# A change to a kernel

A Trainium2 kernel in raw Bass. Each change is traced through the code before it is run; then its result is given, and at the end why.

## The inputs

From the reference program:

~~~python
D_MODEL = 1024
BATCH = 1
SEQ = 256
DEPTH = 2
N_MEM = 256
N_MIXERS = 2
N_CONV_LAYERS = (DEPTH + 1) // 2
N_NSA_LAYERS = DEPTH // 2
CONV_WIDTH = 3
NSA_HEADS = 16
NSA_HEAD_DIM = D_MODEL // NSA_HEADS
NSA_KV_GROUPS = 4
NSA_HPG = NSA_HEADS // NSA_KV_GROUPS
CMP_BLOCK = 32
CMP_STRIDE = 16
CMP_HIDDEN = 2 * NSA_HEAD_DIM
SEL_BLOCK = 64
SEL_TOPK = 16
SEL_FORCE = 1.0e4
WINDOW = 512
Q_BLOCK = 128
XATTN_HEADS = 4
XATTN_HEAD_DIM = 128
XATTN_WIDTH = XATTN_HEADS * XATTN_HEAD_DIM
MIX_WIDTH = D_MODEL + XATTN_WIDTH
CONV_IN_WIDTH = 3 * D_MODEL + XATTN_WIDTH
NSA_IN_WIDTH = (NSA_HEADS * NSA_HEAD_DIM + 6 * NSA_KV_GROUPS * NSA_HEAD_DIM
                + 3 * NSA_HEADS + XATTN_WIDTH)
FFN_HIDDEN = ((8 * D_MODEL + 3 * 256 - 1) // (3 * 256)) * 256
REL_BUCKETS = 32
REL_MAX_DIST = 128
RMS_EPS = 1e-6
NEG = -1e30
kernel_name = "hybrid_shortconv_nsa_interleaved"
_drawn_inputs = setup_inputs
def setup_inputs(seed: int = 0) -> dict:
    key = jax.random.key(seed)
    ks = jax.random.split(key, 24)
    nrm = lambda k, shape, fan_in: jax.random.normal(k, shape, jnp.float32) * (fan_in ** -0.5)
    gain = lambda k, shape: 1.0 + 0.1 * jax.random.normal(k, shape, jnp.float32)
    return {
        "x": jax.random.normal(ks[0], (BATCH, SEQ, D_MODEL), jnp.float32),
        "mem": jax.random.normal(ks[1], (BATCH, N_MEM, D_MODEL), jnp.float32),
        "norm_mix_g": gain(ks[2], (DEPTH, D_MODEL)),
        "norm_mem_g": gain(ks[3], (DEPTH, D_MODEL)),
        "norm_ffn_g": gain(ks[4], (DEPTH, D_MODEL)),
        "norm_final_g": gain(ks[5], (D_MODEL,)),
        "w_in_conv": nrm(ks[6], (N_CONV_LAYERS, D_MODEL, CONV_IN_WIDTH), D_MODEL),
        "conv_w": nrm(ks[7], (N_CONV_LAYERS, CONV_WIDTH, D_MODEL), CONV_WIDTH),
        "w_in_nsa": nrm(ks[8], (N_NSA_LAYERS, D_MODEL, NSA_IN_WIDTH), D_MODEL),
        "cmp_pos_k": 0.1 * jax.random.normal(ks[9], (N_NSA_LAYERS, CMP_BLOCK, NSA_HEAD_DIM), jnp.float32),
        "cmp_w1_k": nrm(ks[10], (N_NSA_LAYERS, CMP_BLOCK * NSA_HEAD_DIM, CMP_HIDDEN), CMP_BLOCK * NSA_HEAD_DIM),
        "cmp_w2_k": nrm(ks[11], (N_NSA_LAYERS, CMP_HIDDEN, NSA_HEAD_DIM), CMP_HIDDEN),
        "cmp_pos_v": 0.1 * jax.random.normal(ks[12], (N_NSA_LAYERS, CMP_BLOCK, NSA_HEAD_DIM), jnp.float32),
        "cmp_w1_v": nrm(ks[13], (N_NSA_LAYERS, CMP_BLOCK * NSA_HEAD_DIM, CMP_HIDDEN), CMP_BLOCK * NSA_HEAD_DIM),
        "cmp_w2_v": nrm(ks[14], (N_NSA_LAYERS, CMP_HIDDEN, NSA_HEAD_DIM), CMP_HIDDEN),
        "rel_bias": 0.5 * jax.random.normal(ks[15], (REL_BUCKETS, NSA_HEADS), jnp.float32),
        "w_mem_kv": nrm(ks[16], (DEPTH, D_MODEL, 2 * XATTN_WIDTH), D_MODEL),
        "w_out": nrm(ks[17], (DEPTH, MIX_WIDTH, D_MODEL), MIX_WIDTH),
        "w_ffn_in": nrm(ks[18], (DEPTH, D_MODEL, 2 * FFN_HIDDEN), D_MODEL),
        "w_ffn_out": nrm(ks[19], (DEPTH, FFN_HIDDEN, D_MODEL), FFN_HIDDEN),
    }
def setup_inputs(seed=0):
    import zlib
    import numpy as np
    out = dict(_drawn_inputs(seed))
    spreads = {}
    factors = {'norm_mem_g': 5.544,
     'cmp_pos_k': 64.0,
     'cmp_pos_v': 3.762,
     'cmp_w1_k': 4.014,
     'cmp_w2_k': 3.787,
     'rel_bias': 2.959}
    for name, (base, spread) in spreads.items():
        noise = np.random.default_rng([zlib.crc32(name.encode()), seed]).standard_normal(out[name].shape)
        drawn = base * np.exp(spread * noise) if base else spread * noise
        out[name] = __import__('jax').numpy.asarray(drawn.astype(out[name].dtype))
    for name, factor in factors.items():
        out[name] = (out[name] * factor).astype(out[name].dtype)
    return out
~~~

## The kernel

This version passes the check below. Parts that the changes do not touch are left out, as marked.

~~~python
from contextlib import ExitStack
import numpy as np
import concourse.bass as bass
from concourse import mybir
ALU = mybir.AluOpType
ACT = mybir.ActivationFunctionType
AX_X = mybir.AxisListType.X
F32 = mybir.dt.float32
F32R = mybir.dt.float32r
P = 128
D, S, M = 1024, 256, 256
KT = D // P
TT = S // P
XH = 4
H, G, HPG, DK = 16, 4, 4, 64
MIXT = (D + XH * P) // P
FT = 2816 // P
CB, CS = 32, 16
NC = (S - CB) // CS + 1
BUCKETS = 32
CHUNK = 8 * P
RING = 6
RAW = RING // 2
AHEAD = 5
# ... lines 25 to 28 left out
SMALL = 16 * 6
# ... lines 30 to 35 left out
START, TOTAL = {}, 0
for _name, _count in PARTS:
    START[_name] = TOTAL
    TOTAL += _count
COUNT = dict(PARTS)
MEM_UNITS = [("mem", a, t) for a in range(XH) for t in range(TT)]
NSA_UNITS = [[("nsa", g, t, a) for t in range(TT) for a in range(HPG)] for g in range(G)]
UNITS = MEM_UNITS + NSA_UNITS[0] + NSA_UNITS[1] + MEM_UNITS + NSA_UNITS[2] + NSA_UNITS[3]
# ... lines 44 to 56 stand in the diff
    return [(n, BESIDE[layer].get(n - first, [])) for n in range(first, end + DRAIN)]
def is_unit(layer, n):
    return FIRST_UNIT[layer] <= n < FIRST_UNIT[layer + 1]
def makes_output(n):
    return UNITS[n][2] == TT - 1 if UNITS[n][0] == "mem" else UNITS[n][3] == HPG - 1
def outputs_before(n, kind=None):
    return sum(makes_output(m) and kind in (None, UNITS[m][0]) for m in range(n))
def values_through(n):
    return sum(UNITS[m][0] == "nsa" or makes_output(m) for m in range(n + 1))
def keys_of(n):
    return TT if UNITS[n][0] == "mem" else 2 * (UNITS[n][2] + 1)
def build(nc, stream, xT, memT, gains, conv_w, cmp_pos, cmp_w2, rel_bias, dist_fwd, ident, outT):
    table_dram = nc.dram_tensor("bias_by_distance", (H, 2 * S), F32, kind="Internal").ap()
    with ExitStack() as ctx:
        def sb(name, shape, dt=F32):
            return ctx.enter_context(nc.sbuf_tensor(name, shape, dt))
        def sem(name):
            return ctx.enter_context(nc.semaphore(name))
# ... lines 75 to 78 left out
        mem = sb("mem", [P, KT, M])
        n_hi = sb("n_hi", [P, KT, S], F32R)
        n_lo = sb("n_lo", [P, KT, S], F32R)
        mix_hi = sb("mix_hi", [P, MIXT, S], F32R)
        mix_lo = sb("mix_lo", [P, MIXT, S], F32R)
        m_hi, m_lo = mix_hi[:, 0:KT], mix_lo[:, 0:KT]
        sq_sum = sb("sq_sum", [P, 2, S])
        rms = sb("rms", [P, S])
        rstd = sb("rstd", [P, S])
        mem_rstd = sb("mem_rstd", [P, M])
        mem_rcol = sb("mem_rcol", [P, TT])
        normed = sb("normed", [P, 2, S])
        gain = sb("gain", [P, 7, KT])
        taps = sb("taps", [P, 3, KT])
        ones = sb("ones", [P, P])
        idt = sb("idt", [P, P])
        eps = sb("eps", [P, 1])
        tab = sb("tab", [BUCKETS + 1, H])
        bias = sb("bias", [P, H, S])
        bias_c = sb("bias_c", [P, TT, H, NC])
        pos = sb("pos", [P, 2, CS])
        w2 = sb("w2", [P, 2, P])
# ... lines 101 to 110 left out
        v_nat = sb("v_nat", [P, TT, 2, G, DK])
        gate = sb("gate", [P, TT, 3, H])
        c_sb = v_nat[:, 0].rearrange("p b g d -> p b (g d)")
        conv = v_nat[:, 1].rearrange("p b g d -> p b (g d)")
# ... lines 115 to 119 left out
        vc = sb("vc", [P, G, HPG * DK])
        lc = sb("lc", [P, H, NC])
        pc = sb("pc", [P, H, 32])
        pcT = sb("pcT", [P, G * TT, P])
        att = sb("att", [P, 3, 2, S])
        probT = sb("probT", [P, 2, 4, P])
        xprobT = sb("xprobT", [P, 2, TT, P])
        fwd = att[0:BUCKETS + 1, 1].rearrange("p b s -> p (b s)")
# ... lines 128 to 134 stand in the diff
        raw_loaded = [sem(f"raw_loaded{i}") for i in range(RAW)]
        hi_ready = sem("hi_ready")
        lo_ready = sem("lo_ready")
        chunk_done = sem("chunk_done")
# ... lines 139 to 141 left out
        small_loaded = sem("small_loaded")
        consts_set = sem("consts_set")
        table_ready = sem("table_ready")
        table_copied = sem("table_copied")
        table_stored = sem("table_stored")
        bias_loaded = sem("bias_loaded")
        dve_step = sem("dve_step")
        out_ready = sem("out_ready")
        out_stored = sem("out_stored")
        NORMS = ["mem0", "x0", "f0", "mem1", "x1", "f1", "end"]
        sq_ready = sem("sq_ready")
        sq_added = sem("sq_added")
        sum_ready = sem("sum_ready")
        rms_ready = sem("rms_ready")
        normed_ready = sem("normed_ready")
        n_hi_ready = sem("n_hi_ready")
        n_lo_ready = sem("n_lo_ready")
        bank_done = sem("bank_done")
        residual_added = sem("residual_added")
        rcol_ready = sem("rcol_ready")
        rcol_copied = sem("rcol_copied")
        mk_copied = sem("mk_copied")
        tile_copied = sem("tile_copied")
# ... lines 165 to 189 left out
        exp_ready = sem("exp_ready")
        prob_ready = sem("prob_ready")
# ... lines 192 to 199 stand in the diff
            return ap.bitcast(F32)
        SUMMED = ["mem0", "x0", "f0", "x1", "f1", "end"]
        ADDS = KT // 2
        def norm_source(name):
            return mem if name.startswith("mem") else h
        def cmp_bank(odd):
            return bank[2 + odd]
        def tile_target(part, j):
            if part.startswith("xq"):
                return xq[:, j], XSCALE
            if part == "q0":
# ... lines 211 to 216 stand in the diff
            sp.dma_start(gain[:], gains).then_inc(gain_loaded, 16)
            for i in range(2):
                half = slice(i * KT // 2, (i + 1) * KT // 2)
                sp.dma_start(mem[:, half], memT[:, half]).then_inc(mem_loaded[i], 16)
            def load(c, slot):
                sp.dma_start(raw[:, slot], stream[c]).then_inc(raw_loaded[slot], 16)
# ... lines 223 to 227 left out
            with sp.Fori(1, full) as i:
                for slot in range(RAW):
                    sp.wait_ge(lo_ready, i * RAW + (slot + 1 - RAW))
                    load(i * RAW + slot, slot)
# ... lines 232 to 234 left out
            for m in range(KT):
                sp.wait_ge(out_ready, m + 1)
                sp.dma_start(outT[:, m], mem[:, m]).then_inc(out_stored, 16)
# ... lines 238 to 255 stand in the diff
        @block.scalar
        def _(act):
            split = [0]
            def split_hi(c, slot, landed, may_wait=True):
                act.wait_ge(raw_loaded[slot % RAW], landed)
                if may_wait:
                    act.wait_ge(chunk_done, c - RING + 1)
                nc.scalar.copy(w_hi[:, slot], raw[:, slot % RAW]).then_inc(hi_ready, 1)
            def split_to(end):
                while split[0] < min(end, TOTAL):
                    c = split[0]
                    split_hi(c, c % RING, 16 * (c // RAW + 1), c >= RING)
                    split[0] += 1
# ... lines 269 to 274 left out
            def copy_tile(c, out, scale=1.0):
                act.wait_ge(chunk_done, c + 1)
                nc.scalar.mul(out, bank[tiles[0] % 2][:, 0:S], scale).then_inc(tile_copied, 1)
                tiles[0] += 1
# ... lines 279 to 282 left out
            def copy_rows(part, outs, factors=(1.0, 1.0)):
                split_to(START[part] + 4 + AHEAD)
                act.wait_ge(chunk_done, START[part] + 4)
                for t, out in enumerate(outs):
                    nc.scalar.mul(out, bank[t][:], factors[t]).then_inc(tile_copied, 1)
# ... lines 288 to 290 left out
            def gained(name):
                src, hi = (mem, m_hi) if name.startswith("mem") else (h, n_hi)
                act.wait_ge(gain_loaded, 16)
                for m in range(KT):
                    if name == "mem0":
                        act.wait_ge(mem_loaded[m // (KT // 2)], 16)
                    elif name != "mem1":
                        act.wait_ge(residual_added, KT // 2 * (SUMMED.index(name) - 2) + m // 2 + 1)
                    nc.scalar.mul(hi[:, m], src[:, m], gain[:, NORMS.index(name), m:m + 1]).then_inc(n_hi_ready, 1)
                    his[0] += 1
            def square(name):
                src, k = norm_source(name), SUMMED.index(name)
                for m in range(KT // 2):
# ... lines 304 to 310 left out
                        act.wait_ge(sq_added, ADDS * k + 1)
                    elif k:
                        act.wait_ge(sq_added, ADDS * (k - 1) + 2 + m)
                    nc.scalar.activation(sq[m % 2][:], src[:, 2 * m:2 * m + 2], ACT.Square).then_inc(sq_ready, 1)
            def root(name):
                act.wait_ge(sum_ready, SUMMED.index(name) + 1)
                act.wait_ge(consts_set, CONSTS)
                nc.scalar.activation(rms[:], bank[7][:, 0:S], ACT.Sqrt, bias=eps[:, 0:1],
                                     scale=1.0 / D).then_inc(rms_ready, 1)
            def norm_hi():
                for m in range(KT):
# ... lines 322 to 327 stand in the diff
                if u[0] == "mem":
                    nc.scalar.activation(att[:, k, 0], b[:, 0:M], ACT.Exp, bias=col[:, k, 0, 0:1],
# ... lines 330 to 332 left out
                for br in range(2):
                    ins = nc.scalar.activation(att[:, k, br, 0:keys], att[:, k, br, 0:keys], ACT.Exp,
                                               bias=col[:, k, 0, br:br + 1], accum_out=col[:, k, 2, br:br + 1])
                ins.then_inc(exp_ready, 1)
            def copy_turned(n):
                u = UNITS[n]
                act.wait_ge(turned, n + 1)
                if u[0] == "mem":
                    if u[2] == 0 and outputs_before(n, "mem"):
                        last = max(m for m in range(n) if UNITS[m][0] == "mem")
                        act.wait_ge(values_done, values_through(last))
                    out, blocks = xprobT[:, :, u[2]], TT
                else:
                    before = [m for m in range(n) if UNITS[m][0] == "nsa" and m % 2 == n % 2]
                    if before:
                        act.wait_ge(values_done, values_through(before[-1]))
                    blocks = keys_of(n)
                    out = probT[:, n % 2, 0:blocks]
                nc.scalar.copy(out, bank[6][:, 0:blocks * P].rearrange("p (b q) -> p b q", q=P)).then_inc(probT_ready, 1)
            def output_hi(n):
# ... lines 353 to 382 stand in the diff
                    act.wait_ge(gate_scaled, f + (layer * FT + 1))
                    nc.scalar.activation(silu[:, parity], silu[:, parity], ACT.Silu).then_inc(silu_ready, 1)
                def hidden_hi(f, parity):
                    act.wait_ge(hid_ready, f + (layer * FT + 1))
                    nc.scalar.copy(hid_hi[:, parity], hid[:, parity]).then_inc(hid_hi_ready, 1)
                gained(f"f{layer}")
                square(f"f{layer}")
                split_to(base + 1 + AHEAD)
# ... lines 391 to 409 left out
                for f in (FT - 2, FT - 1):
                    split_to(base + 3 * f + 1 + AHEAD)
                    gate_silu(f, f % 2)
                    hidden_hi(f, f % 2)
            gained("mem0")
            split_to(1)
            square("mem0")
            split_to(3)
# ... lines 418 to 424 stand in the diff
            act.wait_ge(rcol_ready, 1)
            nc.scalar.copy(mem_rcol[:], bank[6][:, 0:TT]).then_inc(rcol_copied, 1)
            act.wait_ge(rcol_copied, 1)
            mem_factors = [mem_rcol[:, t:t + 1] for t in range(TT)]
            copy_rows("mem_v0", [mv[:, t] for t in range(2)], mem_factors)
            copy_tiles("xq0", [tile_target("xq0", n) for n in range(XH)])
            split_to(START["conv"] + AHEAD)
            with act.Fori(0, KT // 2) as i:
                k = [0]
                for j in (0, 1):
                    split_loop(i, k, 2)
                    act.wait_ge(chunk_done, i * RING + (START["conv"] + 3 * j + 2))
                    nc.scalar.copy(c_sb[:, j], bank[j][:, 0:S]).then_inc(c_copied, 1)
                    split_loop(i, k, 1)
                    act.wait_ge(tok_ready, i * 2 + (j + 1))
                    nc.scalar.copy(mix_hi[:, bass.ds(i * 2 + j, 1)], conv[:, j:j + 1]).then_inc(tok_hi, 1)
# ... lines 441 to 450 left out
            for kv, (raws, w1, tiles_part) in enumerate((("cmp_k", "w1_k", "kq0"), ("cmp_v", "w1_v", "q0"))):
                split_to(START[raws] + 2 + AHEAD)
                act.wait_ge(blocks_ready, kv + 1)
                nc.scalar.copy(r_hi[:], r_raw[:]).then_inc(blocks_hi, 1)
                copy_tiles(tiles_part, [tile_target(tiles_part, j) for j in range(3)])
                split_to(START[w1] + 2 + AHEAD)
                act.wait_ge(chunk_done, START[w1] + 2)
                nc.scalar.activation(hmid[:, kv], bank[2][:, 0:G * NC], ACT.Silu).then_inc(hmid_ready, 1)
            split_to(START["gates"] + 1 + AHEAD)
            act.wait_ge(chunk_done, START["gates"] + 1)
# ... lines 461 to 469 left out
        def _(dve):
            split = [0]
            steps = [0]
            def link(ins):
                steps[0] += 1
                ins.then_inc(dve_step, 1)
                dve.wait_ge(dve_step, steps[0])
# ... lines 477 to 480 left out
            def split_to(end):
                while split[0] < min(end, TOTAL):
                    split_lo(split[0], split[0] % RING)
                    split[0] += 1
# ... lines 485 to 492 left out
            def add_residual(part, b):
                if b < 3:
                    dve.wait_ge(bank_done, residuals[0] // 4 * 3 + b + 1)
                else:
                    dve.wait_ge(chunk_done, START[part] + COUNT[part])
# ... lines 498 to 501 left out
            def gained_lo(name, m):
                src, hi, lo = (mem, m_hi, m_lo) if name.startswith("mem") else (h, n_hi, n_lo)
                dve.wait_ge(gain_loaded, 16)
                if name != "mem0" and name != "mem1":
                    dve.wait_ge(residual_added, KT // 2 * (SUMMED.index(name) - 2) + m // 2 + 1)
                dve.wait_ge(n_hi_ready, his[0] + 1)
                nc.vector.scalar_tensor_tensor(out=lo[:, m], in0=src[:, m],
                                               scalar=gain[:, NORMS.index(name), m:m + 1], in1=f32(hi[:, m]),
                                               op0=ALU.mult, op1=ALU.subtract).then_inc(n_lo_ready, 1)
                his[0] += 1
            def add_squares(name):
                k = SUMMED.index(name)
                dve.wait_ge(sq_ready, KT // 2 * k + 2)
                if k:
                    dve.wait_ge(sum_ready, k)
# ... lines 517 to 519 left out
                    dve.wait_ge(sq_added, ADDS * k + m - 1)
                    nc.vector.tensor_tensor(sq_sum[:], sq_sum[:], sq[m % 2][:], ALU.add).then_inc(sq_added, 1)
                dve.wait_ge(sq_added, ADDS * k + 3)
                nc.vector.tensor_tensor(sq_sum[:, 0], sq_sum[:, 0], sq_sum[:, 1], ALU.add).then_inc(sq_added, 1)
            def inverse(name):
                dve.wait_ge(rms_ready, SUMMED.index(name) + 1)
                link(nc.vector.reciprocal((mem_rstd if name == "mem0" else rstd)[:], rms[:]))
            def norm(name):
                gcol = NORMS.index(name)
                def low(m, n):
                    dve.wait_ge(n_hi_ready, his[0] + 1)
                    nc.vector.tensor_tensor(n_lo[:, m], normed[:, n % 2], f32(n_hi[:, m]), ALU.subtract)\
                        .then_inc(n_lo_ready, 1)
                    his[0] += 1
                for m in range(KT):
                    n = normed_tiles[0]
                    out, done = (mem[:, m], out_ready) if name == "end" else (normed[:, n % 2], normed_ready)
                    if name != "end" and n >= 2:
                        dve.wait_ge(n_lo_ready, his[0])
                    nc.vector.scalar_tensor_tensor(out=out, in0=h[:, m], scalar=gain[:, gcol, m:m + 1], in1=rstd[:],
# ... lines 540 to 545 stand in the diff
            def memory_keys(part, pair):
                dve.wait_ge(chunk_done, START[part] + 2 * pair + 2)
                nc.vector.tensor_tensor(mk[:, 2 * pair:2 * pair + 2], bank[4 + pair][:].rearrange("p (a m) -> p a m", a=2),
                                        mem_rstd[:, None].to_broadcast([P, 2, M]), ALU.mult).then_inc(mk_copied, 1)
            def largest(n):
                u, k, b = UNITS[n], n % 3, bank[4 + n % 2]
# ... lines 552 to 562 left out
            def scale(n):
# ... lines 564 to 570 left out
                keys, head = (u[2] + 1) * P, u[1] * HPG + u[3]
                link(nc.vector.reciprocal(col[:, k, 3], col[:, k, 2]))
                link(nc.vector.tensor_tensor(col[:, k, 4], col[:, k, 3], gate[:, u[2], 1:3, head], ALU.mult))
                for br in range(2):
# ... lines 575 to 598 stand in the diff
                    dve.wait_ge(pc_ready, pair)
                    dve.wait_ge(pcT_ready, pair)
                heads = slice(2 * HPG * pair, 2 * HPG * (pair + 1))
                lcs = lc[:].rearrange("p (t o a) c -> p t o (a c)", t=TT, o=2)
                biases = bias_c[:, :, heads].rearrange("p t (o a) c -> p t o (a c)", o=2)
                for odd in range(2):
                    ins = nc.vector.tensor_tensor(lcs[:, :, odd], cmp_bank(odd)[:, 0:TT * HPG * NC].rearrange(
# ... lines 606 to 612 left out
                link(nc.vector.reduce_sum(colc[:, 2], lc[:], AX_X))
                link(nc.vector.tensor_scalar(colc[:, 2], colc[:, 2], 1e-30, None, ALU.max))
                link(nc.vector.reciprocal(colc[:, 3], colc[:, 2]))
                scaled = colc[:, 3].rearrange("p (t h) -> p t h", t=TT)
                link(nc.vector.tensor_tensor(scaled, scaled, gate[:, :, 0, heads], ALU.mult))
                nc.vector.tensor_tensor(pc[:, :, 0:NC], lc[:], colc[:, 3, :, None].to_broadcast([P, H, NC]), ALU.mult)\
                    .then_inc(pc_ready, 1)
# ... lines 620 to 634 stand in the diff
                        elif what == "cmp_turn":
                            pair = which[0]
# ... lines 637 to 643 stand in the diff
                    dve.wait_ge(chunk_done, done)
                    if not (layer == 0 and isinstance(f, int) and f < 2):
                        dve.wait_ge(hid_lo_ready, f + (layer * FT - 1))
                    nc.vector.tensor_tensor(silu[:, parity], bank[4 + parity][:, 0:S], rstd[:], ALU.mult)\
                        .then_inc(gate_scaled, 1)
                    nc.vector.tensor_tensor(hid[:, parity], bank[4 + parity][:, S:2 * S], rstd[:], ALU.mult)\
# ... lines 650 to 660 left out
                name, part = f"f{layer}", f"out{layer}"
# ... lines 662 to 689 left out
                split[0] += FFN_LOOPS * RING
                for f in (FT - 2, FT - 1):
                    scale_gate_up(f, f % 2, base + 3 * f + 1)
                    split_to(base + 3 * f + 1 + AHEAD)
                    hidden(f, f % 2)
                    hidden_lo(f, f % 2)
# ... lines 696 to 703 stand in the diff
            add_squares("mem0")
            split_to(3)
            add_squares("x0")
# ... lines 707 to 716 stand in the diff
            with dve.Fori(0, KT // 2) as i:
                k = [0]
# ... lines 719 to 723 left out
                for j in (0, 1):
# ... lines 725 to 734 left out
                    dve.wait_ge(chunk_done, i * RING + (START["conv"] + 3 * j + 3))
                    nc.vector.tensor_tensor(conv[:, j], bank[4 + j][:, 0:S], conv[:, j], ALU.mult).then_inc(tok_ready, 1)
                    dve.wait_ge(tok_hi, ft + 1)
                    nc.vector.tensor_tensor(mix_lo[:, bass.ds(ft, 1)], conv[:, j:j + 1], f32(mix_hi[:, bass.ds(ft, 1)]),
                                            ALU.subtract).then_inc(tok_lo, 1)
# ... lines 740 to 752 left out
            def blocks(kv, part):
                for pair in range(2):
                    dve.wait_ge(chunk_done, START[part] + pair + 1)
                    for gg in range(2):
                        for half in range(2):
                            src = bank[4 + pair][64 * gg:64 * gg + 64, CS * half:CS * (half + NC)]
                            at = slice(64 * half, 64 * half + 64)
                            ins = nc.vector.tensor_tensor(
# ... lines 761 to 763 left out
            def blocks_low(kv):
                dve.wait_ge(blocks_hi, kv + 1)
                nc.vector.tensor_tensor(r_lo[:], r_raw[:], f32(r_hi[:]), ALU.subtract).then_inc(blocks_lo, 1)
# ... lines 767 to 775 left out
            dve.wait_ge(chunk_done, START["w1_k"] + 2)
# ... lines 777 to 791 left out
            for t in range(TT):
                last = (t + 1) * P - CB
                blocks_seen = min(NC, last // CS + 1)
                stop = last - blocks_seen * CS
                ins = nc.vector.tensor_copy(bias_c[:, t, :, 0:blocks_seen],
                                            bias[:, :, last:(None if stop < 0 else stop):-CS])
            link(ins)
            attention(1)
            split_to(START["ffn1"] + AHEAD)
            ffn(1)
            inverse("end")
# ... lines 803 to 831 stand in the diff
                    pe.wait_ge(lo_ready, c + 1)
                    for kt in (2 * j, 2 * j + 1):
                        cols = slice(kt % 2 * 512, kt % 2 * 512 + 512)
                        for t in range(TT):
                            at = slice(t * P, t * P + P)
                            nc.tensor.matmul(bank[t][:], x_hi[:, kt, at], w_hi[:, slot, cols], start=kt == 0, stop=False)
                            nc.tensor.matmul(bank[t][:], x_lo[:, kt, at], w_hi[:, slot, cols], start=False, stop=False)
                            ins = nc.tensor.matmul(bank[t][:], x_hi[:, kt, at], w_lo[:, slot, cols],
                                                   start=False, stop=kt == KT - 1)
                    ins.then_inc(chunk_done, 1)
                copied[0] += 2
            squares = [0]
            def sum_squares():
                k = squares[0]
                pe.wait_ge(sq_added, ADDS * (k + 1))
                if k:
                    pe.wait_ge(rms_ready, k)
# ... lines 849 to 862 stand in the diff
                u, b = UNITS[n], bank[4 + n % 2]
                if n >= 2:
                    pe.wait_ge(exp_ready if UNITS[n - 2][0] == "mem" else max_ready, n - 1)
                if u[0] == "mem":
# ... lines 867 to 875 left out
            def turn(n):
# ... lines 877 to 880 left out
                for at in range(blocks):
                    br, kt = (0, at) if UNITS[n][0] == "mem" else divmod(at, blocks // 2)
# ... lines 883 to 885 left out
            def values(n):
# ... lines 887 to 890 left out
                if outputs_before(n) and (u[0] == "mem" or u[3] == 0):
                    pe.wait_ge(out_lo, outputs_before(n))
                if u[0] == "mem":
# ... lines 894 to 896 left out
                    ins.then_inc(values_done, 1)
                    return
# ... lines 899 to 922 stand in the diff
                    pe.wait_ge(pcT_copied, pair)
                for odd in range(2):
                    for t in range(TT):
                        for a in range(HPG):
                            at, g = t * HPG + a, 2 * pair + odd
                            ins = nc.tensor.matmul(cmp_bank(odd)[:, at * NC:(at + 1) * NC], query(g, a, t),
                                                   kc[64 * odd:64 * odd + 64, g], start=True, stop=True)
                ins.then_inc(sc_ready, 1)
            def compressed_turn(pair):
                pe.wait_ge(pc_ready, pair + 1)
                for k in range(2 * TT):
                    odd, t = divmod(k, TT)
                    at = (t * 2 + odd) * HPG
# ... lines 936 to 942 stand in the diff
                    pe.wait_ge(pcT_copied, 2) if layer else pe.wait_ge(tok_lo, KT)
                if layer or kt >= KT:
                    unit = [n for n in range(FIRST_UNIT[layer], FIRST_UNIT[layer + 1]) if makes_output(n)
# ... lines 946 to 952 stand in the diff
                    if is_unit(layer, n - 3):
# ... lines 954 to 974 stand in the diff
                    mix_out(layer, j)
            def ffn(layer):
                base = START[f"ffn{layer}"]
                def gate_up(f, parity, c, slot, normed=None):
# ... lines 979 to 990 left out
                with pe.Fori(0, FFN_LOOPS) as i:
                    for j in (0, 1):
                        c = base + 5 + 3 * j
                        gate_up(i * 2 + (2 + j), j, i * RING + c, c)
                        down(i * 2 + (1 + j), 1 - j, i * RING + (c + 2), c + 2)
# ... lines 996 to 999 left out
                down(FT - 1, (FT - 1) % 2, base + 3 * FT - 1, base + 3 * FT - 1, last=True)
            def memory_keys(part, pair, normed=None):
# ... lines 1002 to 1014 stand in the diff
                ins = nc.tensor.matmul(bank[6][:, t:t + 1], mem_rstd[:, t * P:t * P + P], idt[:, 0:1],
                                       start=True, stop=True)
            ins.then_inc(rcol_ready, 1)
            pe.wait_ge(n_lo_ready, 2 * KT)
            project_tiles("xq0", n_hi, n_lo)
            def conv_tile(j, c, slot):
                project(c, slot % RING, bank[j][:, 0:S], n_hi, n_lo)
                project(c + 1, (slot + 1) % RING, bank[j][:, S:2 * S], n_hi, n_lo)
                project(c + 2, (slot + 2) % RING, bank[4 + j][:, 0:S], n_hi, n_lo)
            pe.wait_ge(tile_copied, copied[0])
            pe.wait_ge(mk_copied, 2)
# ... lines 1026 to 1033 left out
            pe.wait_ge(table_copied, 1)
# ... lines 1035 to 1042 left out
            pe.wait_ge(mk_copied, 4)
# ... lines 1044 to 1047 left out
            def hidden(kv, part):
                pe.wait_ge(blocks_lo, kv + 1)
                for j in range(2):
# ... lines 1051 to 1057 left out
                    ins.then_inc(chunk_done, 1)
# ... lines 1059 to 1064 left out
            nc.tensor.matmul(bank[3][:, 0:G * NC], w2[:, 0], hmid[:, 0], start=True, stop=True).then_inc(kvc_ready, 1)
# ... lines 1066 to 1069 left out
            for t in range(TT):
                at, out = slice(t * P, t * P + P), bank[6][:, t * 3 * H:(t + 1) * 3 * H]
# ... lines 1072 to 1076 left out
            ins.then_inc(chunk_done, 1)
# ... lines 1078 to 1084 left out
            pe.wait_ge(tile_copied, copied[0])
# ... lines 1086 to 1090 left out
def layout(x):
# ... lines 1092 to 1098 left out
    conv, nsa = x["w_in_conv"][0], x["w_in_nsa"][0]
# ... lines 1100 to 1166 left out
~~~

## The check

Each version is built for the chip and then run in the instruction-level simulator with its race detector on. The run must end, and the outputs must be finite and agree with the reference within bounds. A version can fail by a data race, a semaphore race, a deadlock, NaN or inf, wrong values, a read of memory that it has not written, or a refusal by the build. The simulator fills memory that was never written with NaN and refuses most reads of bytes that still belong to an earlier tile. The race detector takes semaphore waits and drains, with what follows from them, as order. Queue order serves between TensorE's matmuls and transposes, except in the row-tile case below; on another engine it does not order a compute instruction's write after an earlier compute instruction's read, whatever the distance. It also counts as data races, when nothing orders them, two engines on one PSUM bank and 32-partition quadrant, reads included; two matmuls from different row tiles of one tiling mode into one bank and quadrant; and two Pool instructions in which different Q7 cores both read or both write the same 16 partitions, the cores being counted from each operand's start partition. A wait on an engine's compute instruction covers its earlier compute instructions. Most reads of SBUF or PSUM bytes last written under another tensor's name are refused, padding included.

## Change 1, to the kernel above

~~~diff
--- before.py
+++ after.py
@@ -44,13 +44,16 @@
 FIRST_UNIT = [0, len(MEM_UNITS), len(UNITS)]
 DRAIN = 5
 OUT_ORDER = [list(range(MIXT)), [0, 1, 2, 3, 8, 9, 10, 11, 4, 5, 6, 7]]
+def halves(items, starts):
+    return [(r + half, item + (half,)) for item, r in zip(items, starts) for half in range(2)]
+def by_step(pairs):
+    return {r: [item for at, item in pairs if at == r] for r, _ in pairs}
 BESIDE = [
-    {**{r: [("out", r)] for r in range(KT)}, 9: [("out", 8)], 11: [("out", 9)], 12: [("out", 10)]},
-    {0: [("cmp_scores", 0)], 2: [("cmp_turn", 0)],
-     **{r: [("tile", "kq1", j)] for j, r in enumerate((1, 3, 4, 6, 8, 9))},
-     **{r: [("tile", "xq1", j)] for j, r in enumerate((11, 12, 14, 15))},
-     16: [("cmp_scores", 1)], 18: [("cmp_turn", 1)],
-     **{r: [("out", j)] for j, r in enumerate((20, 22, 24, 26, 28, 30, 33, 36, 38, 40))}},
+    by_step([(r, ("out", j, half)) for j, r in enumerate([*range(KT), 9, 11, 12]) for half in range(2)]),
+    by_step([(0, ("cmp_scores", 0)), (2, ("cmp_turn", 0)), (13, ("cmp_scores", 1)), (15, ("cmp_turn", 1))]
+            + halves([("tile", "kq1", j) for j in range(6)], range(0, 12, 2))
+            + halves([("tile", "xq1", j) for j in range(XH)], range(12, 20, 2))
+            + halves([("out", j) for j in range(10)], [*range(20, 36, 2), 37, 39])),
 ]
 def steps_of(layer):
     first, end = FIRST_UNIT[layer], FIRST_UNIT[layer + 1]
@@ -128,7 +131,6 @@
         tab_row = att[0:H, 2].rearrange("p b s -> p (b s)")
         r_raw = att[:].rearrange("p a b s -> p (a b s)")[:, 0:CS * G * NC]\
             .rearrange("p (l g c) -> p l g c", l=CS, g=G)
-        o_nat = sb("o_nat", [P, 2, HPG * DK])
         col = sb("col", [P, 3, 5, 2])
         colc = sb("colc", [P, 4, H])
         bank = [ctx.enter_context(nc.psum_tensor(f"bank{i}", [P, 512], F32)) for i in range(8)]
@@ -192,8 +194,6 @@
         turned = sem("turned")
         probT_ready = sem("probT_ready")
         values_done = sem("values_done")
-        o_copied = sem("o_copied")
-        oT_ready = sem("oT_ready")
         out_hi = sem("out_hi")
         out_lo = sem("out_lo")
         def f32(ap):
@@ -211,6 +211,11 @@
                 return q_sb[:, 1 + j], SCALE
             pair = int(part[-1])
             return (ks[:, j, pair], 1.0) if j < 2 else (q_sb[:, 4 * pair + j - 2], SCALE)
+        def output_of(n, mix):
+            u = UNITS[n]
+            return mix[:, KT + u[1]] if u[0] == "mem" else mix[:, 2 * u[1]:2 * u[1] + 2, u[2] * P:u[2] * P + P]
+        def output_psum(n):
+            return bank[7][:, 0:S] if UNITS[n][0] == "mem" else bank[7][:, 0:S].rearrange("p (h q) -> p h q", h=2)
         block = ctx.enter_context(nc.Block())
         @block.sync
         def _(sp):
@@ -238,18 +243,20 @@
             sp.wait_ge(out_stored, 16 * KT)
         @block.gpsimd
         def _(pool):
-            pool.dma_start(tab[0:BUCKETS, :], rel_bias).then_inc(small_loaded, 16)
-            for tile, src in ((fwd, dist_fwd), (idt[:], ident), (taps[:], conv_w), (pos[:], cmp_pos), (w2[:], cmp_w2)):
-                pool.dma_start(tile, src).then_inc(small_loaded, 16)
             for n, (tile, value) in enumerate(((ones, 1.0), (eps, EPS), (vpad, 0.0),
                                                (bias_c, NEG), (tab[BUCKETS:BUCKETS + 1, :], NEG), (pc, 0.0),
                                                (vc, 0.0))):
                 if n:
                     pool.wait_ge(consts_set, n)
                 nc.gpsimd.memset(tile if tile.shape[0] == 1 else tile[:], value).then_inc(consts_set, 1)
+                if n == 1:
+                    for small, src in ((tab[0:BUCKETS, :], rel_bias), (fwd, dist_fwd), (idt[:], ident),
+                                       (taps[:], conv_w), (pos[:], cmp_pos), (w2[:], cmp_w2)):
+                        pool.dma_start(small, src).then_inc(small_loaded, 16)
             pool.wait_ge(table_copied, 1)
             pool.dma_start(table_dram, tab_row).then_inc(table_stored, 16)
             pool.wait_ge(table_stored, 16)
+            pool.wait_ge(chunk_done, START["conv"])
             rows = bass.AP(tensor=table_dram.tensor, offset=DIST0 - (P - 1), ap=[[1, P], [2 * S, H], [1, S]])
             pool.dma_start(bias[:], rows).then_inc(bias_loaded, 16)
             pool.wait_ge(bias_loaded, 16)
@@ -322,6 +329,8 @@
                     act.wait_ge(normed_ready, normed_tiles[0] + 1)
                     nc.scalar.copy(n_hi[:, m], normed[:, normed_tiles[0] % 2]).then_inc(n_hi_ready, 1)
                     normed_tiles[0] += 1
+                    if m % 2:
+                        split_to(split[0] + 1)
             def exp(n):
                 u, k, b = UNITS[n], n % 3, bank[4 + n % 2]
                 act.wait_ge(max_ready, n + 1)
@@ -353,30 +362,25 @@
                 if not makes_output(n):
                     return
                 u = UNITS[n]
-                if u[0] == "mem":
-                    act.wait_ge(values_done, values_through(n))
-                    nc.scalar.copy(mix_hi[:, KT + u[1]], bank[7][:, 0:S]).then_inc(out_hi, 1)
-                else:
-                    act.wait_ge(oT_ready, outputs_before(n, "nsa") + 1)
-                    nc.scalar.copy(mix_hi[:, 2 * u[1]:2 * u[1] + 2, u[2] * P:u[2] * P + P],
-                                   bank[7][:, S:2 * S].rearrange("p (h q) -> p h q", h=2)).then_inc(out_hi, 1)
+                act.wait_ge(values_done, values_through(n))
+                nc.scalar.copy(output_of(n, mix_hi), output_psum(n)).then_inc(out_hi, 1)
             def attention(layer):
                 chunk = START["out0"] if layer == 0 else START["kq1"]
                 for n, beside in steps_of(layer):
                     split_to(chunk + AHEAD)
+                    if is_unit(layer, n - 5):
+                        output_hi(n - 5)
                     if is_unit(layer, n - 3):
                         copy_turned(n - 3)
                     if is_unit(layer, n):
                         exp(n)
-                    if is_unit(layer, n - 5):
-                        output_hi(n - 5)
                     for what, *which in beside:
-                        if what == "tile":
-                            copy_tile(chunk, *tile_target(*which))
+                        if what == "tile" and which[-1]:
+                            copy_tile(chunk, *tile_target(*which[:-1]))
                         elif what == "cmp_scores":
                             act.wait_ge(lc_ready, which[0] + 1)
                             nc.scalar.activation(lc[:], lc[:], ACT.Exp).then_inc(lc_exp, 1)
-                        chunk += what in ("tile", "out")
+                        chunk += what in ("tile", "out") and which[-1]
             def ffn(layer):
                 base = START[f"ffn{layer}"]
                 def gate_silu(f, parity):
@@ -418,7 +422,6 @@
             square("x0")
             split_to(AHEAD)
             root("mem0")
-            split_to(START["mem_v0"] + AHEAD)
             root("x0")
             norm_hi()
             split_to(START["xq0"] + AHEAD)
@@ -540,6 +543,8 @@
                                                    op0=ALU.mult, op1=ALU.mult).then_inc(done, 1)
                     if name != "end" and m >= 1:
                         low(m - 1, n - 1)
+                    if name != "end" and m % 2:
+                        split_to(split[0] + 1)
                     normed_tiles[0] += 1
                 if name != "end":
                     low(KT - 1, normed_tiles[0] - 1)
@@ -575,24 +580,12 @@
                     ins = nc.vector.tensor_scalar(att[:, k, br, 0:keys], att[:, k, br, 0:keys],
                                                   col[:, k, 4, br:br + 1], None, ALU.mult)
                 ins.then_inc(prob_ready, 1)
-            def copy_output(n):
-                if UNITS[n][0] == "nsa" and makes_output(n):
-                    k = outputs_before(n, "nsa")
-                    dve.wait_ge(values_done, values_through(n))
-                    if k >= 2:
-                        dve.wait_ge(oT_ready, k - 1)
-                    nc.vector.tensor_copy(o_nat[:, k % 2], bank[7][:, 0:HPG * DK]).then_inc(o_copied, 1)
             def output_lo(n):
                 if not makes_output(n):
                     return
-                u = UNITS[n]
                 dve.wait_ge(out_hi, outputs_before(n) + 1)
-                if u[0] == "mem":
-                    lo, hi, src = mix_lo[:, KT + u[1]], mix_hi[:, KT + u[1]], bank[7][:, 0:S]
-                else:
-                    part = (slice(None), slice(2 * u[1], 2 * u[1] + 2), slice(u[2] * P, u[2] * P + P))
-                    lo, hi, src = mix_lo[part], mix_hi[part], bank[7][:, S:2 * S].rearrange("p (h q) -> p h q", h=2)
-                nc.vector.tensor_tensor(lo, src, f32(hi), ALU.subtract).then_inc(out_lo, 1)
+                nc.vector.tensor_tensor(output_of(n, mix_lo), output_psum(n), f32(output_of(n, mix_hi)),
+                                        ALU.subtract).then_inc(out_lo, 1)
             def compressed(pair):
                 dve.wait_ge(sc_ready, pair + 1)
                 if pair:
@@ -620,15 +613,13 @@
             def attention(layer):
                 chunk = START["out0"] if layer == 0 else START["kq1"]
                 for n, beside in steps_of(layer):
-                    if is_unit(layer, n - 5):
-                        copy_output(n - 5)
                     if is_unit(layer, n):
                         largest(n)
+                    if is_unit(layer, n - 5):
+                        output_lo(n - 5)
                     split_to(chunk + AHEAD)
                     if is_unit(layer, n - 1):
                         scale(n - 1)
-                    if is_unit(layer, n - 5):
-                        output_lo(n - 5)
                     for what, *which in beside:
                         if what == "cmp_scores":
                             compressed(*which)
@@ -637,7 +628,7 @@
                             dve.wait_ge(pcT_ready, pair + 1)
                             nc.vector.tensor_copy(pcT[:, 4 * pair:4 * pair + 4],
                                                   bank[2][:].rearrange("p (u q) -> p u q", q=P)).then_inc(pcT_copied, 1)
-                        chunk += what in ("tile", "out")
+                        chunk += what in ("tile", "out") and which[-1]
             def ffn(layer):
                 base = START[f"ffn{layer}"]
                 def scale_gate_up(f, parity, done):
@@ -696,8 +687,6 @@
                 for b in range(4):
                     add_residual(f"ffn{layer}", b)
                 add_squares("x1" if layer == 0 else "end")
-            dve.wait_ge(table_ready, 1)
-            nc.vector.tensor_copy(tab_row, bank[2][0:H, :]).then_inc(table_copied, 1)
             for m in range(KT):
                 gained_lo("mem0", m)
             split_to(1)
@@ -707,10 +696,11 @@
             split_to(AHEAD)
             inverse("mem0")
             memory_keys("mem_k0", 0)
-            split_to(START["mem_v0"] + AHEAD)
-            memory_keys("mem_k0", 1)
             inverse("x0")
             norm("x0")
+            memory_keys("mem_k0", 1)
+            dve.wait_ge(table_ready, 1)
+            nc.vector.tensor_copy(tab_row, bank[2][0:H, :]).then_inc(table_copied, 1)
             split_to(START["conv"] + AHEAD)
             per = 2 * 4
             conv_steps = steps[0]
@@ -803,29 +793,33 @@
             norm("end")
         @block.tensor
         def _(pe):
+            def half_of(half):
+                return range(KT) if half is None else range(half * KT // 2, (half + 1) * KT // 2)
             def three_passes(out, slot, cols, x_hi, x_lo, start, stop, **kw):
                 nc.tensor.matmul(out, w_hi[:, slot, cols], x_hi, start=start, stop=False, **kw)
                 nc.tensor.matmul(out, w_hi[:, slot, cols], x_lo, start=False, stop=False, **kw)
                 return nc.tensor.matmul(out, w_lo[:, slot, cols], x_hi, start=False, stop=stop, **kw)
-            def project(c, slot, out, x_hi, x_lo, normed=None):
+            def project(c, slot, out, x_hi, x_lo, normed=None, half=None):
                 pe.wait_ge(lo_ready, c + 1)
-                for kt in range(KT):
+                for kt in half_of(half):
                     if normed is not None:
                         pe.wait_ge(n_lo_ready, normed * KT + kt + 1)
                     ins = three_passes(out, slot, slice(kt * P, kt * P + P), x_hi[:, kt], x_lo[:, kt],
                                        kt == 0, kt == KT - 1)
-                ins.then_inc(chunk_done, 1)
+                if half != 0:
+                    ins.then_inc(chunk_done, 1)
             copied = [0]
-            def project_tile(c, x_hi, x_lo, normed=None):
+            def project_tile(c, x_hi, x_lo, normed=None, half=None):
                 if copied[0] >= 2:
                     pe.wait_ge(tile_copied, copied[0] - 1)
-                project(c, c % RING, bank[copied[0] % 2][:, 0:S], x_hi, x_lo, normed)
-                copied[0] += 1
+                project(c, c % RING, bank[copied[0] % 2][:, 0:S], x_hi, x_lo, normed, half)
+                copied[0] += half != 0
             def project_tiles(part, x_hi, x_lo, normed=None):
                 for n in range(COUNT[part]):
                     project_tile(START[part] + n, x_hi, x_lo, normed if n == 0 else None)
             def project_rows(part, x_hi, x_lo):
-                pe.wait_ge(tile_copied, copied[0])
+                if copied[0]:
+                    pe.wait_ge(tile_copied, copied[0])
                 for j in range(4):
                     c = START[part] + j
                     slot = c % RING
@@ -849,14 +843,15 @@
                     pe.wait_ge(out_lo, outputs_before(FIRST_UNIT[(k - 1) // 2]))
                 nc.tensor.matmul(bank[7][:, 0:S], ones[:], sq_sum[:, 0], start=True, stop=True).then_inc(sum_ready, 1)
                 squares[0] += 1
-            def accumulate(c, slot, x_hi, x_lo, first, last):
+            def accumulate(c, slot, x_hi, x_lo, first, last, half=None):
                 pe.wait_ge(lo_ready, c + 1)
-                for m in range(KT):
+                for m in half_of(half):
                     ins = three_passes(bank[m // 2][:, m % 2 * S:m % 2 * S + S], slot, slice(m * P, m * P + P),
                                        x_hi, x_lo, first and m % 2 == 0, last, skip_group_check=True)
                     if last and m % 2 and m < KT - 1:
                         ins.then_inc(bank_done, 1)
-                ins.then_inc(chunk_done, 1)
+                if half != 0:
+                    ins.then_inc(chunk_done, 1)
             def query(g, a, t):
                 return q_sb[64 * (g % 2):64 * (g % 2) + 64, 4 * (g // 2) + a, t * P:t * P + P]
             def scores(n):
@@ -899,24 +894,16 @@
                 g, t, a = u[1:]
                 if a == 0:
                     pe.wait_ge(pcT_copied, g // 2 + 1)
-                    nc.tensor.matmul(bank[7][:, 0:HPG * DK], pcT[:, g * TT + t], vc[:, g], start=True, stop=False,
-                                     skip_group_check=True)
+                    for half in range(2):
+                        nc.tensor.matmul(bank[7][:, half * P:half * P + P], vc[:, g, half * P:half * P + P],
+                                         pcT[:, g * TT + t], start=half == 0, stop=False, skip_group_check=True)
                 for br in range(2):
                     for kt in range(t + 1):
                         last = a == HPG - 1 and br == 1 and kt == t
-                        ins = nc.tensor.matmul(bank[7][:, a * DK:(a + 1) * DK], probT[:, n % 2, br * (t + 1) + kt],
-                                               v_nat[:, kt, br, g], start=False, stop=last, skip_group_check=True)
+                        ins = nc.tensor.matmul(bank[7][DK * (a % 2):DK * (a % 2) + DK, a // 2 * P:a // 2 * P + P],
+                                               v_nat[:, kt, br, g], probT[:, n % 2, br * (t + 1) + kt],
+                                               start=False, stop=last, skip_group_check=True)
                 ins.then_inc(values_done, 1)
-            def turn_output(n):
-                if UNITS[n][0] == "nsa" and makes_output(n):
-                    k = outputs_before(n, "nsa")
-                    pe.wait_ge(o_copied, k + 1)
-                    if outputs_before(n):
-                        pe.wait_ge(out_lo, outputs_before(n))
-                    for half in range(2):
-                        ins = nc.tensor.transpose(bank[7][:, S + half * P:S + half * P + P],
-                                                  o_nat[:, k % 2, half * P:half * P + P], idt[:])
-                    ins.then_inc(oT_ready, 1)
             def compressed_scores(pair):
                 pe.wait_ge(kvc_copied, 1 + HPG)
                 if pair:
@@ -936,7 +923,7 @@
                     ins = nc.tensor.transpose(bank[2][:, k * P:k * P + P],
                                               pc[:, at:at + HPG].rearrange("p h c -> p (h c)"), idt[:])
                 ins.then_inc(pcT_ready, 1)
-            def mix_out(layer, j):
+            def mix_out(layer, j, half=None):
                 c, kt = START[f"out{layer}"] + j, OUT_ORDER[layer][j]
                 if j == 0:
                     pe.wait_ge(tile_copied, copied[0])
@@ -946,7 +933,7 @@
                             and (UNITS[n][:2] == ("mem", kt - KT) if kt >= KT
                                  else UNITS[n][0] == "nsa" and UNITS[n][1] == kt // 2)][-1]
                     pe.wait_ge(out_lo, outputs_before(unit) + 1)
-                accumulate(c, c % RING, mix_hi[:, kt], mix_lo[:, kt], j == 0, j == MIXT - 1)
+                accumulate(c, c % RING, mix_hi[:, kt], mix_lo[:, kt], j == 0, j == MIXT - 1, half)
             def attention(layer):
                 chunk, outs = (START["out0"] if layer == 0 else START["kq1"]), 0
                 for n, beside in steps_of(layer):
@@ -954,21 +941,19 @@
                         turn(n - 3)
                     if is_unit(layer, n):
                         scores(n)
-                    if is_unit(layer, n - 5):
-                        turn_output(n - 5)
                     if is_unit(layer, n - 4) and UNITS[n - 4][-1] > 0:
                         values(n - 4)
                     for what, *which in beside:
                         if what == "tile":
-                            project_tile(chunk, n_hi, n_lo)
+                            project_tile(chunk, n_hi, n_lo, half=which[-1])
                         elif what == "out":
-                            mix_out(layer, which[0])
-                            outs += 1
+                            mix_out(layer, *which)
+                            outs += which[-1]
                         elif what == "cmp_scores":
                             compressed_scores(*which)
                         else:
                             compressed_turn(*which)
-                        chunk += what in ("tile", "out")
+                        chunk += what in ("tile", "out") and which[-1]
                     if is_unit(layer, n - 4) and UNITS[n - 4][-1] == 0:
                         values(n - 4)
                 for j in range(outs, MIXT):
@@ -1002,13 +987,13 @@
                 for a in range(2):
                     c = START[part] + 2 * pair + a
                     project(c, c % RING, bank[4 + pair][:, a * M:a * M + M], m_hi, m_lo, None if a else normed)
-            pe.wait_ge(small_loaded, SMALL)
+            memory_keys("mem_k0", 0, NORMS.index("mem0"))
             pe.wait_ge(consts_set, CONSTS)
-            nc.tensor.matmul(bank[2][0:H, :], tab[:], fwd, start=True, stop=True).then_inc(table_ready, 1)
-            memory_keys("mem_k0", 0, NORMS.index("mem0"))
             sum_squares()
             memory_keys("mem_k0", 1)
             sum_squares()
+            pe.wait_ge(small_loaded, SMALL)
+            nc.tensor.matmul(bank[2][0:H, :], tab[:], fwd, start=True, stop=True).then_inc(table_ready, 1)
             project_rows("mem_v0", m_hi, m_lo)
             pe.wait_ge(mk_copied, 1)
             for t in range(TT):
~~~

### Trace

1. Hunks, roughly in diff order.
- `BESIDE`: tiles and layer-1 outs become two halves; pair 1's `cmp_scores` and `cmp_turn` move to 13 and 15.
- `o_nat`, `o_copied`, `oT_ready`, `copy_output` and `turn_output` go. `output_of` and `output_psum` come in, over bank 7 columns 0:256.
- Pool: small DMAs follow the second memset; a `chunk_done` wait precedes the bias DMA.
- `norm_hi` (ACT) and `norm` (DVE): one weight split after every odd m.
- ACT attention: `output_hi` first, with copies only on second halves. DVE attention: `output_lo` after `largest`.
- ACT start: `split_to(START["mem_v0"] + AHEAD)` between the two `root` calls is removed. DVE start: the same split is removed, and `memory_keys(…, 1)` and the table copy move after `norm("x0")`.
- PE: `half` arguments; `values` gives transposed output; the table matmul moves after the second `sum_squares`.

2. Half arithmetic. `half_of(0)` is 0..3, `half_of(1)` is 4..7 and None is 0..7. `ins` increments `chunk_done` only when `half != 0`, so once per chunk. `copied[0] += half != 0` adds 0, then 1. `chunk += what in (...) and which[-1]` adds False, 0 or 1 in the same places on all three engines. Banks 0 and 1 have no other PE writer between a tile's halves: scores use banks 4 and 5, turning 6, values 7, compression 2 and 3. For outs, half 0 touches banks 0 and 1 and half 1 banks 2 and 3, each with its own `first` start. Closed.

3. Transposed values. For a = 0, `vc[:, g, half*P:...]` is a [128,128] stationary operand and `pcT` a [128,128] moving one. The first has start set and clears the bits of bank 7 on four quadrants; the second finds its columns' bits clear and overwrites, as the Trainium skill's PSUM page describes. Head a then adds at partitions 64·(a%2) and columns 128·(a//2). That agrees with vc's column a·64+d = 128·(a//2) + 64·(a%2) + d. All contract over 128 partitions, so there is one row tile; output partitions 0 and 64 are legal column positions. `output_of` puts column half h into mix tile 2g+h, the old place. Closed.

4. Is bank 7 rewritten before it is drained? `values` for a = 0 or a mem unit waits `out_lo >= outputs_before(n)`; DVE's `output_lo` waits `out_hi`, and ACT's `output_hi` waits `values_done`. At layer-1 step 12, PE's `values` of unit 8 needs the output of unit 7. ACT handles that first in step 12 and DVE after `largest`, and PE issued unit 7's values in step 11. No cycle.

5. Pair 1's scores at step 13 read `q_sb[:, 7]`, copied from kq1 tile 5 by ACT in step 11. The xq1 tile at step 12 waits only `tile_copied >= copied[0] - 1`, which covers tile 4. Is tile 5 covered? PE's `values(9)` precedes the beside work in step 13 and consumes `probT` from `copy_turned(9)`, which ACT issues in step 12 after the tile copy. The `probT_ready` wait stands in left-out lines. With that wait, it closes. What orders the mem scores after the xq1 copies is also in left-out lines; xq1 tile a is copied at step 13+2a and first used at step 16+2a, so production is in time.

6. Layer-1 outs: j = 7 (kt 11) starts at 34 and needs unit 23, finished at step 28. j = 8 (kt 4) starts at 37 and needs unit 31, finished at 36. Feasible. `range(outs, MIXT)` does the last two.

7. Start-up, with `rms`. It is a single buffer [P, S]. Writer: `root`, `nc.scalar.activation(rms[:], bank[7]...)`, for mem0 and then x0. Reader: `inverse`, `nc.vector.reciprocal(..., rms[:])`, for each. `inverse("mem0")` waits `rms_ready >= 1`, which orders the read after the first write. Question: what orders ACT's second write after DVE's first read?

8. `root("x0")` has two waits. `consts_set` concerns Pool. `sum_ready >= 2` comes from PE's second `sum_squares`, which waits `sq_added >= ADDS * 2 = 8` and `rms_ready >= 1`, plus `out_lo >= 0`. The eighth `sq_added` is the last instruction of DVE's `add_squares("x0")`, which stands before `split_to(AHEAD)` and `inverse("mem0")` in DVE order. `rms_ready >= 1` is ACT's own first root. Neither follows the reciprocal.

9. Could PE's other work on that path bring the order in? Before the second `sum_squares`, PE runs `memory_keys("mem_k0", 1)`, chunks 2 and 3, whose `project` waits `lo_ready` 3 and 4. DVE makes those low parts in `split_to(3)` and `split_to(AHEAD)`, with AHEAD 5, still before `inverse("mem0")`. There is no `mk_copied` wait there, and the table matmul comes later.

10. Could ACT's own earlier waits do it? Before `root("mem0")` ACT has split chunks 0 to 4. Chunk 4's `raw_loaded` needs SP's wait `lo_ready >= 2`, again early on DVE. Between the two roots the new code has no instruction.

11. What order did the old code have? Taking mem_k0 and mem_v0 as four chunks each, ACT split chunks 5 to 8 between the roots. Chunk 8's load needs `lo_ready >= 2*3 + (3 - 3) = 6`, that is chunk 5's low part, which DVE made after `inverse("mem0")`; `link` waits on that reciprocal. So the removed `split_to(START["mem_v0"] + AHEAD)` carried the write-after-read order through raw slot reuse. The new splits in `norm_hi` come after `root("x0")`, too late.

12. So ACT's second Sqrt may overwrite `rms` while DVE's reciprocal for mem0 is yet to read it. DVE's `rms_ready >= 1` is also met at 2, so no hang results. If the overwrite came first, `mem_rstd` would hold x0's statistic, but the unordered pair alone is a fault for the detector.

13. Remaining start-up. ACT's chunks 5 to 8 in `norm_hi` wait `chunk_done` at most 3, and PE's mem_k0 supplies four. DVE's late `memory_keys(…, 1)` waits `chunk_done` 4, already supplied. Table copy, store, then bias DMA: `chunk_done >= START["conv"]` needs no bias work beforehand in the printed lines. Pool's DMA into `tab[0:BUCKETS]` and its memset of the last row are disjoint. No stall appears before the race.

14. Weighing: the transposed values, the halves and the reordering hold on the printed lines. The unordered read and write of `rms` near the start exists on every schedule and is met first. The forecast is a data race in SBUF between the VectorE reciprocal for mem0 and the ScalarE Sqrt for x0.

Verdict before the run: it fails with a data race (chance of passing: 5 in 100).

### Result

The version failed with a data race.

~~~text
RaceCondition: Single-core race (core 0)
WRITE(rms) without proper synchronization with prior op READ(rms) which is DVE instruction #22, but this WRITE is only synchronized with DVE instructions through #20.
Prior Instruction I-1252 : DVE Reciprocal wait:S[rms_ready]>=1 out=[dt.float32@mem_rstd_set:[[256, 128], [1, 256]]] in=[dt.float32@rms_set:[[256, 128], [1, 256]]]  update:S[dve_step]++1
Current Instruction I-196 : ACT Activation wait:S[consts_set]>=7 out=[dt.float32@rms_set:[[256, 128], [1, 256]]] in=[dt.float32@bank7_set:[[512, 128], [1, 256]], dt.float32@eps_set:[[1, 128], [1, 1]], 0.0009765625, 0] func=ActivationFunctionType.Sqrt  update:S[rms_ready]++1
~~~

## Trying a fix

Steps 7 to 12 found it: the WRITE, I-196, is `root("x0")`, covered on DVE only through #20; the READ of `rms`, #22, is `inverse("mem0")`. A wait on `mk_copied`, incremented after that reciprocal's `link`, supplies the order. Restoring only ACT's removed split would deadlock over chunk 8.

~~~diff
--- before.py
+++ after.py
@@ -423,4 +423,5 @@
             split_to(AHEAD)
             root("mem0")
+            act.wait_ge(mk_copied, 1)
             root("x0")
             norm_hi()
~~~

The first `mk_copied` increment follows the `dve_step` wait on the mem0 reciprocal, so the second Sqrt comes after that read. It needs only `chunk_done >= 2` and the first root, both supplied without `root("x0")`, so no cycle arises. The second increment follows `norm("x0")`, hence this wait, so the count is safe. The likelier risk is another fault in the reordered start, the extra splits at x1 or left-out attention waits; a pass is more likely than not. Chance of passing: 76 in 100.

The patched version passed the check.

The run confirms that the `mk_copied` wait removes the race on `rms` and that no second fault shows in the simulator; the patched version was not run on a chip. It cures the fault. It orders slightly more than the reciprocal, since ACT also awaits the first key scaling on DVE, and gives up that overlap only. `root` has no such wait of its own: later norms still depend on other waits.

## Why change 1 failed

The deciding rule comes from the check: a write after another engine's read needs a semaphore path from that read or from a later compute instruction or drain of the reading engine, and none existed. Before the change the raw slot reuse behind chunk 8 gave that order incidentally. The Trainium skill's architecture overview says that engines run in parallel and that unsynchronised access to one memory is a real hazard, so a chip could invert the wrong statistic; the failing version was not run there.

The trace in hindsight. The forecast was right, and by the right cause. Steps 7 to 11 decided it. Recount: `ADDS` is 4, so `ADDS * 2` is 8; chunk 8 is slot 2 of trip 2, and 2*3 + (3 - 3) = 6 holds.

Step 5 rested on left-out lines for the `probT_ready` wait and for what orders the memory queries, as it said. Step 11 took four chunks each for mem_k0 and mem_v0; the project and row loops support that. The patched version keeps the transposed values, the halves and the new order, which settles those doubts for the simulator only.

To carry over. When a change removes or moves work between two writes of a single buffer, check whether the buffer's write-after-read order ran through that work's waits, such as those of a slot reuse, rather than through a semaphore of its own.
